# A change to a kernel

A Trainium2 kernel in Tile. Each change is traced through the code before it is run; then its result is given, and at the end why.

## The inputs

From the reference program:

~~~python
D_MODEL = 1024
BATCH = 1
SEQ = 1024
DEPTH = 2
N_MIXERS = 2
N_ATTN_LAYERS = (DEPTH + 1) // 2
N_POOL_LAYERS = DEPTH // 2
GRID_W = 64
EPS = 1e-6
HEAD_DIM = 64
N_HEADS = D_MODEL // HEAD_DIM
N_KV_HEADS = 4
GQA_GROUP = N_HEADS // N_KV_HEADS
Q_BLOCK = 128
ROPE_THETA = 10000.0
ROPE_PAIRS = HEAD_DIM // 4
QKV_DIM = (N_HEADS + 2 * N_KV_HEADS) * HEAD_DIM
POOL_WINDOWS = (2, 4, 8, 16)
N_POOL_GROUPS = len(POOL_WINDOWS)
POOL_GROUP_W = D_MODEL // N_POOL_GROUPS
MEM_LEN = 256
X_HEADS = 4
X_HEAD_DIM = D_MODEL // X_HEADS
D_FF = 2816
CONV_W = 3
kernel_name = "hybrid_axial_gqa_pool_encoder"
_drawn_inputs = setup_inputs
def setup_inputs(seed: int = 0) -> dict:
    key = jax.random.key(seed)
    ks = jax.random.split(key, 24)
    f32 = jnp.float32
    def nrm(k, shape, scale):
        return jax.random.normal(k, shape, f32) * scale
    def gain(k, shape):
        return 1.0 + 0.05 * jax.random.normal(k, shape, f32)
    na, nb = N_ATTN_LAYERS, N_POOL_LAYERS
    return {
        "x": nrm(ks[0], (BATCH, SEQ, D_MODEL), 1.0),
        "mem": nrm(ks[1], (BATCH, MEM_LEN, D_MODEL), 1.0),
        "attn_norm": gain(ks[2], (na, D_MODEL)),
        "attn_w_qkv": nrm(ks[3], (na, D_MODEL, QKV_DIM), D_MODEL ** -0.5),
        "attn_q_gain": gain(ks[4], (na, HEAD_DIM)),
        "attn_k_gain": gain(ks[5], (na, HEAD_DIM)),
        "attn_w_o": nrm(ks[6], (na, N_HEADS * HEAD_DIM, D_MODEL), (N_HEADS * HEAD_DIM) ** -0.5),
        "pool_norm": gain(ks[7], (nb, D_MODEL)),
        "pool_w": nrm(ks[8], (nb, N_POOL_GROUPS, POOL_GROUP_W, POOL_GROUP_W), POOL_GROUP_W ** -0.5),
        "pool_scale": gain(ks[9], (nb, D_MODEL)),
        "xattn_norm": gain(ks[10], (DEPTH, D_MODEL)),
        "mem_norm": gain(ks[11], (DEPTH, D_MODEL)),
        "xattn_w_q": nrm(ks[12], (DEPTH, D_MODEL, D_MODEL), D_MODEL ** -0.5),
        "xattn_w_kv": nrm(ks[13], (DEPTH, D_MODEL, 2 * D_MODEL), D_MODEL ** -0.5),
        "xattn_w_o": nrm(ks[14], (DEPTH, D_MODEL, D_MODEL), D_MODEL ** -0.5),
        "ffn_norm": gain(ks[15], (DEPTH, D_MODEL)),
        "ffn_w_up": nrm(ks[16], (DEPTH, D_MODEL, 2 * D_FF), D_MODEL ** -0.5),
        "ffn_conv_w": nrm(ks[17], (DEPTH, CONV_W, 2 * D_FF), CONV_W ** -0.5),
        "ffn_conv_b": nrm(ks[18], (DEPTH, 2 * D_FF), 0.02),
        "ffn_w_down": nrm(ks[19], (DEPTH, D_FF, D_MODEL), D_FF ** -0.5),
        "final_norm": gain(ks[20], (D_MODEL,)),
    }
def setup_inputs(seed=0):
    import zlib
    import numpy as np
    out = dict(_drawn_inputs(seed))
    spreads = {}
    factors = {'attn_norm': 8.0,
     'attn_q_gain': 8.0,
     'attn_k_gain': 8.0,
     'xattn_norm': 7.677,
     'mem_norm': 5.33,
     'ffn_conv_b': 9.59,
     'pool_norm': 3.791,
     'pool_scale': 3.934,
     'ffn_norm': 3.691}
    for name, (base, spread) in spreads.items():
        noise = np.random.default_rng([zlib.crc32(name.encode()), seed]).standard_normal(out[name].shape)
        drawn = base * np.exp(spread * noise) if base else spread * noise
        out[name] = __import__('jax').numpy.asarray(drawn.astype(out[name].dtype))
    for name, factor in factors.items():
        out[name] = (out[name] * factor).astype(out[name].dtype)
    return out
~~~

## The kernel

This version passes the check below. Parts that the changes do not touch are left out, as marked.

~~~python
from contextlib import ExitStack
from functools import partial
import numpy as np
import concourse.bass as bass
import concourse.tile as tile
from concourse import mybir
from concourse.masks import make_identity
F32 = mybir.dt.float32
F32R = mybir.dt.float32r
AF = mybir.ActivationFunctionType
OP = mybir.AluOpType
AX = mybir.AxisListType
P = 128
D = 1024
S = 1024
NT = S // P
NK = D // P
GRID_W = 64
EPS = 1e-6
HD = 64
NH = 16
NKV = 4
ROPE_THETA = 10000.0
ROPE_PAIRS = HD // 4
WINDOWS = (2, 4, 8, 16)
MEM = 256
XH = 4
XHD = D // XH
FF = 2816
NF = FF // P
PAD = 8
PIECE = P - 2 * PAD
NPIECE = -(-S // PIECE)
LAST = S - (NPIECE - 1) * PIECE
POOL_ORDER = ((0, "rest"), (2, "stage"), (3, "split"), (5, "norm"), (1, "fetch"), (10, "go"), (6, "split2"),
              (4, "stage2"), (12, "go2"), (4, "out"), (1, "scale"), (2, "mix"), (5, "turn"))
TA, E0, ES, EN = 0, 3, 2, 3
N_SLOTS = 20
def rope_tables():
    rows = S // GRID_W
    row = np.repeat(np.arange(rows, dtype=np.float32), GRID_W)
    col = np.tile(np.arange(GRID_W, dtype=np.float32), rows)
    inv = (np.float32(ROPE_THETA) ** (-np.arange(ROPE_PAIRS, dtype=np.float32) / np.float32(ROPE_PAIRS))).astype(np.float32)
    ang = np.stack([row[:, None] * inv, col[:, None] * inv], axis=1).astype(np.float32)
    c, s = np.cos(ang), np.sin(ang)
    cos = np.stack([c, c], axis=2).reshape(S, HD)
    sin = np.stack([-s, s], axis=2).reshape(S, HD)
    return np.ascontiguousarray(np.concatenate([cos, sin], axis=1).astype(np.float32))
def band_table():
    t = np.arange(S)
    parts = []
    for w in WINDOWS:
        lo, hi = np.clip(t - w // 2, 0, S), np.clip(t + w - w // 2, 0, S)
        inside = (t[:, None] >= lo[None, :]) & (t[:, None] < hi[None, :])
        b = inside / (hi - lo)[None, :].astype(np.float64) - np.eye(S)
        first, last = np.zeros((P, PIECE)), np.zeros((P, LAST))
        first[PAD:] = b[:P - PAD, :PIECE]
        last[:LAST + PAD] = b[S - LAST - PAD:, S - LAST:]
        parts += [b[PIECE - PAD:2 * PIECE + PAD, PIECE:2 * PIECE], first, last]
    return np.ascontiguousarray(np.concatenate(parts, axis=1).astype(np.float32))
def skewed(n, *stages):
    for step in range(n + max(lag for lag, _ in stages)):
        for lag, stage in stages:
            if 0 <= step - lag < n:
                stage(step - lag)
class Slots:
    def __init__(self, tiles):
        self.tiles = tiles
        self.freed = {(i, h): 0 for i in range(len(tiles)) for h in range(2)}
        self.clock = 0
    def whole(self):
        return [i for i in range(len(self.tiles)) if (i, 0) in self.freed and (i, 1) in self.freed]
    def get(self):
        i = min(self.whole(), key=lambda i: max(self.freed[i, 0], self.freed[i, 1]))
        del self.freed[i, 0], self.freed[i, 1]
        return i
    def put(self, *slots):
        self.put_half(*((i, h) for i in slots for h in range(2)))
    def get_half(self):
        h = min(self.freed, key=lambda h: (self.freed[h], (h[0], 1 - h[1]) in self.freed))
        del self.freed[h]
        return h
    def put_half(self, *hs):
        self.clock += 1
        for h in hs:
            self.freed[h] = self.clock
    def v(self, i, a):
        return self.tiles[i].rearrange("p (a b) -> p a b", a=a)
    def hv(self, h):
        return self.tiles[h[0]][:, h[1] * 1024:(h[1] + 1) * 1024]
class Seven:
    LO, HI = slice(0, 512), slice(512, 1024)
    def __init__(self, kn, w, columns, X, Xd, gain):
        self.kn, self.nc, self.R = kn, kn.nc, kn.R
        self.w, self.columns, self.X, self.Xd, self.gain = w, columns, X, Xd, gain
        self.H, self.raws, self.ops, self.bank, self.spare, self.ps, self.r = {}, {}, {}, {}, [], {}, {}
    def rows(self, t):
        self.nc.sync.dma_start(out=self.Xd[t * P:(t + 1) * P, :], in_=self.X[t])
        self.r[t] = self.kn.row_rstd(self.X[t])
    def norm(self, t):
        x = self.X[t]
        self.nc.vector.scalar_tensor_tensor(x, x, self.r.pop(t), self.gain, op0=OP.mult, op1=OP.mult)
    def turn(self, t):
        self.ps[t] = [self.kn.psB() for _ in range(2)]
        for b in range(NK):
            self.nc.tensor.transpose(self.ps[t][b // 4][:, b % 4 * P:(b % 4 + 1) * P],
                                     self.X[t][:, b * P:(b + 1) * P], self.kn.ident)
    def parts(self, name, t):
        if name not in self.H:
            self.H[name] = [self.R.get(), self.R.get()]
        return (self.R.v(s, 4)[:, :, t // 2 * P:(t // 2 + 1) * P] for s in self.H[name])
    def keep(self, name, t, src):
        self.kn.hi_lo(*self.parts(name, t), src.rearrange("p (a b) -> p a b", a=4))
    def late(self, name, t):
        lo, hi = self.LO, self.HI
        src = {"T2": self.X[t][:, hi], "T3": self.X[t][:, lo], "T4": self.X[t - 1][:, hi]}[name]
        self.keep(name, t, src)
    def sub(self, e, out, p, q):
        e.tensor_tensor(out=out, in0=p, in1=q, op=OP.subtract)
    def take1(self, t):
        nc, ps, lo, hi = self.nc, self.ps[t], self.LO, self.HI
        x, y = self.X[t - t % 2], self.X[t]
        nc.scalar.copy(y[:, lo], ps[0])
        if t % 2:
            self.sub(nc.vector, x[:, lo], ps[0], x[:, lo])
            self.sub(nc.vector, y[:, hi], ps[1], x[:, lo])
            self.sub(nc.vector, y[:, lo], ps[1], y[:, lo])
    def take2(self, t):
        nc, ps, lo, hi = self.nc, self.ps.pop(t), self.LO, self.HI
        x, y = self.X[t - t % 2], self.X[t]
        if t % 2 == 0:
            nc.scalar.copy(y[:, hi], ps[1])
            self.keep("B11", t, ps[0])
            self.keep("B21", t, ps[1])
        else:
            self.keep("T1", t, x[:, lo])
            self.keep("B22", t, ps[1])
            if t < 4:
                self.fourth(nc.gpsimd, t)
    def fourth(self, e, t):
        x, y, hi = self.X[t - 1], self.X[t], self.HI
        self.sub(e, x[:, hi], x[:, hi], y[:, hi])
    def load(self, f, js=(0, 1)):
        tiles = self.raws.setdefault(f, [])
        more = len(js) if js == (0,) else 4 - len(tiles)
        tiles.extend(self.spare.pop(0) if self.spare else self.kn.scr() for _ in range(more))
        for j in js:
            c = self.columns(f)[j]
            src = self.w[:, c:c + P].rearrange("(k p) n -> p k n", p=P)
            self.nc.sync.dma_start(out=tiles[j].rearrange("p (k n) -> p k n", k=NK), in_=src)
    def blocks(self, f):
        names = (("A11", "A12"), ("A21", "A22"), ("S1", "S2"), ("S3", "S4"))
        return {n: r[:, h * 512:(h + 1) * 512] for r, pair in zip(self.raws[f], names) for h, n in enumerate(pair)}
    def sums(self, f, *which):
        b = self.blocks(f)
        how = {"S1": ("A21", "A22", OP.add), "S2": ("S1", "A11", OP.subtract), "S4": ("A12", "S2", OP.subtract),
               "S3": ("A11", "A21", OP.subtract)}
        for n in which:
            p, q, op = how[n]
            self.nc.vector.tensor_tensor(out=b[n], in0=b[p], in1=b[q], op=op)
    def halves(self, h):
        return self.R.hv(h)[:, :512], self.R.hv(h)[:, 512:]
    def split(self, f, *names):
        for name in names:
            h = self.ops[f, name] = self.R.get_half()
            self.kn.hi_lo(*self.halves(h), self.blocks(f)[name])
    def product(self, f, left, right, out, start):
        R = self.R
        ah, al = (x.rearrange("p (k n) -> p k n", k=4) for x in self.halves(self.ops[f, left]))
        bh, bl = (R.v(s, 4) for s in self.H[right])
        for k in range(4):
            self.kn.mm3(out, ah[:, k], al[:, k], bh[:, k], bl[:, k], start and k == 0, k == 3, not start)
        R.put_half(self.ops.pop((f, left)))
    @staticmethod
    def half(u, h):
        return u.rearrange("p (t h c) -> p h t c", h=2, c=P)[:, h]
    def put(self, u, h, p):
        self.nc.scalar.copy(self.half(u, h), p.rearrange("p (t c) -> p t c", c=P))
    def add(self, u, h, p):
        u = self.half(u, h)
        self.nc.vector.tensor_tensor(out=u, in0=p.rearrange("p (t c) -> p t c", c=P), in1=u, op=OP.add)
    def p2(self, f):
        x = self.kn.psA()[:, :512]
        self.product(f, "A12", "B21", x, True)
        u = self.bank[f] = {"g": self.kn.scr()}
        return lambda: self.put(u["g"], 0, x)
    def p1(self, f):
        u = self.bank[f]
        z = u["z"] = self.kn.psB()
        self.product(f, "A11", "B11", z, True)
        return lambda: self.add(u["g"], 0, z)
    def p5(self, f):
        u = self.bank[f]
        y = u["y"] = self.kn.psB()
        self.product(f, "S1", "T1", y, True)
        u["v"] = self.kn.scr()
        return lambda: self.put(u["v"], 1, y)
    def p6(self, f):
        u = self.bank[f]
        self.product(f, "S2", "T2", u["z"], False)
        return lambda: self.put(u["g"], 1, u["z"])
    def p3(self, f):
        u = self.bank[f]
        self.product(f, "S4", "B22", u["y"], False)
        return lambda: self.add(u["g"], 1, u["y"])
    def p7(self, f):
        u = self.bank[f]
        self.product(f, "S3", "T3", u["z"], False)
        return lambda: self.add(u["v"], 1, u["z"])
    def p4(self, f):
        u = self.bank[f]
        self.product(f, "A22", "T4", u["z"], False)
        return lambda: self.put(u["v"], 0, u["z"])
    def begin(self, gemm, add, free, between, gate):
        late, split = self.late, self.split
# ... lines 216 to 238 left out
        read = {2: self.p2(0), 1: self.p1(0)}
# ... lines 240 to 244 left out
        read[2], read[0], read[5] = self.p2(1), self.p1(1), self.p5(0)
# ... lines 246 to 250 left out
        read[6] = self.p6(0)
# ... lines 252 to 256 left out
        read[3] = self.p3(0)
# ... lines 258 to 266 left out
        read[7] = self.p7(0)
# ... lines 268 to 274 left out
        read[4] = self.p4(0)
        self.sums(1, "S1")
        split(1, "S1")
        read[5] = self.p5(1)
# ... lines 279 to 285 left out
        read[5]()
    def done(self, f):
        self.spare.extend(self.raws.pop(f)[1 if f == 1 else 0:])
class Kernel:
    def __init__(self, ctx, tc, a, out):
        self.ctx, self.tc, self.nc, self.a, self.out = ctx, tc, tc.nc, a, out
        pool = lambda name, **k: ctx.enter_context(tc.tile_pool(name=name, bufs=1, **k))
        self.cst = pool("cst")
        self.rp = pool("rslots")
        self.fp = pool("fp")
        self.st = pool("st")
        self.R = Slots([self.rp.tile([P, 2048], F32R, name=f"R{i}") for i in range(N_SLOTS)])
        nc = self.nc
        self.ident = self.cst.tile([P, P], F32, name="ident")
        make_identity(nc, self.ident)
        self.mh = self.cst.tile([P, 8], F32, name="mh")
        nc.vector.memset(self.mh, -0.5)
    def psA(self):
        return self.ps.tile([P, 1024], F32, name="pA", bufs=self.banks[0])
    def psB(self):
        return self.ps.tile([P, 512], F32, name="pB", bufs=self.banks[1])
    def psum(self, name, *banks):
        self.banks = banks
        self.ps = self.tc.tile_pool(name=name, bufs=1, space=bass.MemoryType.PSUM, reuse_waits="tile")
        return self.ps
    def scr(self):
        return self.fp.tile([P, 1024], F32, name="scr", bufs=6)
    def stat(self, n, name):
        return self.st.tile([P, n], F32, name=name, bufs=4)
    def hi_lo(self, hi, lo, src, scale=None):
        nc = self.nc
        if scale is None:
            nc.scalar.activation(hi, src, AF.Copy)
            nc.vector.tensor_tensor(out=lo, in0=src, in1=hi.bitcast(F32), op=OP.subtract)
        else:
            nc.scalar.activation(hi, src, AF.Copy, scale=scale)
            nc.vector.scalar_tensor_tensor(lo, src, scale, hi.bitcast(F32), op0=OP.mult, op1=OP.subtract)
    def load_w(self, hi, lo, src, a):
        rv = self.scr().rearrange("p (a b) -> p a b", a=a)
        self.nc.sync.dma_start(out=rv, in_=src)
        self.hi_lo(hi, lo, rv)
    def load_piece(self, w, c0, slots):
        src = w[:, c0:c0 + 256].rearrange("(k p) n -> p k n", p=P)
        h, l = (self.R_(s).rearrange("p (a b) -> p a b", a=8) for s in slots)
        for g in range(2):
            self.load_w(h[:, 4 * g:4 * g + 4], l[:, 4 * g:4 * g + 4], src[:, 4 * g:4 * g + 4, :], 4)
    def stage_piece(self, w, c0, slots, gs=(0, 1)):
        src = w[:, c0:c0 + 256].rearrange("(k p) n -> p k n", p=P)
        h, l = (self.R_(s).rearrange("p (a b) -> p a b", a=8) for s in slots)
        parts = []
        for g in gs:
            raw = self.scr().rearrange("p (a b) -> p a b", a=4)
            self.nc.sync.dma_start(out=raw, in_=src[:, 4 * g:4 * g + 4, :])
            parts.append(lambda raw=raw, g=g: self.hi_lo(h[:, 4 * g:4 * g + 4], l[:, 4 * g:4 * g + 4], raw))
        return parts
    def R_(self, s):
        return self.R.tiles[s] if isinstance(s, int) else s
    def load_rows(self, w, n):
        slots = [self.R.get() for _ in range(4)]
        src = w[:, n * 512:(n + 1) * 512].rearrange("(k p) n -> p k n", p=P)
        for g in range(2):
            h, l = (self.R.v(s, 4) for s in slots[2 * g:2 * g + 2])
            for k in range(2):
                self.load_w(h[:, 2 * k:2 * k + 2], l[:, 2 * k:2 * k + 2],
                            src[:, 4 * g + 2 * k:4 * g + 2 * k + 2, :], 2)
        return slots
    def bcast(self, row):
        t = self.scr()
        n = row.shape[0]
        self.nc.sync.dma_start(out=t[:, :n], in_=bass.AP(tensor=row.tensor, offset=row.offset, ap=[[0, P], [1, n]]))
        return t[:, :n]
    def rstd(self, ss, n, width):
        nc = self.nc
        m = ss.shape[0]
        ms = self.stat(n, "ms")[:m]
        nc.gpsimd.tensor_scalar(ms, ss, 1.0 / width, EPS, op0=OP.mult, op1=OP.add)
        r = self.stat(n, "rs")[:m]
        nc.gpsimd.tensor_tensor(out=r, in0=ms, in1=self.mh[:m, :n], op=OP.pow)
        return r
    def row_rstd(self, x, junk=None):
        ss = self.stat(1, "ss")[:x.shape[0]]
        junk = self.psA() if junk is None else junk
        self.nc.scalar.activation(junk, x, AF.Square, accum_out=ss)
        return self.rstd(ss, 1, D)
    def normed(self, x, gain, dst):
        r = self.row_rstd(x, None if x is dst else dst)
        self.nc.vector.scalar_tensor_tensor(dst, x, r, gain, op0=OP.mult, op1=OP.mult)
    def transposed(self, src, put):
        for g in range(2):
            p = self.psB().rearrange("p (a b) -> p a b", a=4)
            for k in range(4):
                b = 4 * g + k
                self.nc.tensor.transpose(p[:, k, :], src[:, b * P:(b + 1) * P], self.ident)
            put(g, p)
    def mm3(self, out, ah, al, bh, bl, start, stop, more=False):
        mm = partial(self.nc.tensor.matmul, skip_group_check=more)
        mm(out, ah, bh, start=start, stop=False)
        mm(out, ah, bl, start=False, stop=False)
        mm(out, al, bh, start=False, stop=stop)
    def put_T(self, slots, t):
        def put(g, p):
            h, l = (self.R.v(s, 4)[:, :, (t % 4) * P:(t % 4 + 1) * P] for s in slots[2 * g:2 * g + 2])
            self.hi_lo(h, l, p)
        return put
    def blk(self, slots, k, cols):
        h, l = slots[2 * (k // 4):2 * (k // 4) + 2]
        return self.R.v(h, 4)[:, k % 4, cols], self.R.v(l, 4)[:, k % 4, cols]
    def project(self, w, lhs, X, norm, free, ahead):
        ws = None
        go = []
        for n in range(2):
            ws = self.load_rows(w, n)
            def gemm(t):
                p = self.psB()
                for k in range(NK):
                    self.mm3(p, *lhs(t, k), *self.blk(ws, k, slice(0, 512)), k == 0, k == NK - 1)
                x = X[t][:, n * 512:(n + 1) * 512]
                self.nc.vector.tensor_tensor(out=x, in0=p, in1=x, op=OP.add)
                if n:
                    norm[0](t)
                    free(t)
                    if t == NT - 3:
                        go.append(ahead())
            def turn(t):
                if t == NT - 1:
                    go[0]()
                norm[1](t)
            skewed(NT, (0, gemm), *([(1, turn)] if n else []))
            self.R.put(*ws)
    def norm_into(self, X, gain):
        hT, hs = [], {}
        def first(t):
            hs[t] = self.scr()
            self.normed(X[t], gain, hs[t])
        def second(t):
            if t % 4 == 0:
                hT.append([self.R.get() for _ in range(4)])
            self.transposed(hs.pop(t), self.put_T(hT[t // 4], t))
        return (first, second), hT
    def attention(self):
        nc, R, a, tc = self.nc, self.R, self.a, self.tc
        w = a["attn_w_qkv"][0]
        xin = a["x"][0]
        K = [[R.get() for _ in range(2)] for _ in range(2)]
        V = [R.get() for _ in range(2)]
        units = [(j, hh, i) for j in range(NT // 2) for hh in range(NH) for i in range(2)]
        Q, prs, OT, sums = {}, {}, [], {}
        def scores(u):
            if u in prs:
# ... lines 435 to 453 left out
        def early(u):
            if u < EN:
                scores(u)
        with tc.tile_pool(name="qk", bufs=1, reuse_waits="tile") as qk, self.psum("psq", 1, 6) as self.ps:
            T = [qk.tile([P, 2048], F32R, name=f"T{i}") for i in range(2)]
            wk, wv, w0 = [T[0], T[1]], [R.get(), R.get()], [R.get(), R.get()]
            gain = None
            tabs = {}
            def tables():
                tab = qk.tile([P, NT, 2, HD], F32, name="tab")
                nc.sync.dma_start(out=tab.rearrange("p t i c -> p t (i c)"),
                                  in_=a["rope"].rearrange("(t p) c -> p t c", p=P))
                gq = self.cst.tile([P, HD], F32, name="gq")
                gk = self.cst.tile([P, HD], F32, name="gk")
# ... lines 468 to 471 left out
                for dst, g in ((tk, gk), (tab, gq)):
                    nc.gpsimd.tensor_tensor(out=dst[:, :, 0], in0=tab[:, :, 0],
                                            in1=g[:, None, :].to_broadcast([P, NT, HD]), op=OP.mult)
                    d6, t6 = (x[:, :, 1].rearrange("p t (x i c) -> p t x i c", x=2, i=2) for x in (dst, tab))
                    g4 = g.rearrange("p (x i c) -> p x i c", x=2, i=2)
                    for x in range(2):
                        for i in range(2):
                            nc.gpsimd.tensor_tensor(out=d6[:, :, x, i], in0=t6[:, :, x, i],
                                                    in1=g4[:, None, x, 1 - i].to_broadcast([P, NT, ROPE_PAIRS]),
                                                    op=OP.mult)
                tabs["k"], tabs["q"] = tk, tab
            hT = [[R.get() for _ in range(4)] for _ in range(2)]
            def lhs(t):
                return lambda k: self.blk(hT[t // 4], k, slice((t % 4) * P, (t % 4 + 1) * P))
            def piece_gemm(p, t, ws):
                wh, wl = (self.R_(s).rearrange("p (a b) -> p a b", a=8) for s in ws)
                for k in range(NK):
                    ah, al = lhs(t)(k)
                    self.mm3(p, ah, al, wh[:, k], wl[:, k], k == 0, k == NK - 1)
            def head_rstd(p):
                ss = self.stat(4, "ss4")
                sq = qk.tile([P, 256], F32, name="sq", bufs=2)
                nc.scalar.activation(sq, p, AF.Square)
                nc.vector.tensor_reduce(ss, sq.rearrange("p (h c) -> p h c", h=4), axis=AX.X, op=OP.add)
                return self.rstd(ss, 4, HD)
            def roped(p, r, tab, t):
                qn = qk.tile([P, 256], F32, name="qn", bufs=2)
                q3 = qn.rearrange("p (h c) -> p h c", h=4)
                nc.vector.tensor_tensor(out=q3, in0=p.rearrange("p (h c) -> p h c", h=4),
                                        in1=r[:, :, None].to_broadcast([P, 4, HD]), op=OP.mult)
                b = qk.tile([P, 256], F32, name="rb", bufs=2)
                q5 = qn.rearrange("p (h x i c) -> p h x i c", h=4, x=2, i=2)
                b5 = b.rearrange("p (h x i c) -> p h x i c", h=4, x=2, i=2)
                s5 = tab[:, t, 1].rearrange("p (x i c) -> p x i c", x=2, i=2)
                for i in range(2):
                    nc.vector.tensor_tensor(out=b5[:, :, :, i, :], in0=q5[:, :, :, 1 - i, :],
                                            in1=s5[:, None, :, i, :].to_broadcast([P, 4, 2, ROPE_PAIRS]), op=OP.mult)
                nc.vector.tensor_tensor(out=q3, in0=q3, in1=tab[:, t, 0][:, None, :].to_broadcast([P, 4, HD]), op=OP.mult)
                nc.gpsimd.tensor_tensor(out=qn, in0=qn, in1=b, op=OP.add)
                return q3
            def split_k(kr, half):
                kst = R.hv(half)[:, :768].rearrange("p (h i c) -> p h i c", h=4, i=3)
                nc.scalar.activation(kst[:, :, 0:3:2], kr[:, :, None, :].to_broadcast([P, 4, 2, HD]), AF.Copy)
                nc.vector.tensor_tensor(out=kst[:, :, 1], in0=kr, in1=kst[:, :, 0].bitcast(F32), op=OP.subtract)
                return kst
            def turn_k(kst, t):
                for i in range(2):
                    p = self.psB().rearrange("p (a b) -> p a b", a=4)
                    for h in range(4):
                        nc.tensor.transpose(p[:, h, :], kst[:, h, i:i + 2].rearrange("p a b -> p (a b)").bitcast(F32),
                                            self.ident)
                    o = R.v(K[i][t // 4], 4)[:, :, (t % 4) * P:(t % 4 + 1) * P]
                    (nc.vector.tensor_copy if i else nc.scalar.copy)(o, p)
            def split_q(q3):
                qst = qk.tile([P, 4, 2 * HD], F32R, name="qst", bufs=3)
                self.hi_lo(qst[:, :, :HD], qst[:, :, HD:], q3)
                return qst
            def turn_q(qst, t, slot):
                p = self.psB().rearrange("p (a b) -> p a b", a=4)
                for h in range(4):
                    nc.tensor.transpose(p[:, h, :], qst[:, h, :].bitcast(F32), self.ident)
                nc.scalar.copy(R.v(slot, 4)[:, :, (t % 4) * P:(t % 4 + 1) * P], p)
            sets = {(0, 0): w0}
            order = [(half, g) for half in range(2) for g in range(NKV)]
            items = [None] * NT + [(half, g, t) for half, g in order for t in range(4 * half, 4 * half + 4)]
            hs, ps, rs, turned = {}, {}, {}, {}
            kst = [R.get_half() for _ in range(2)]
            def load(i):
                hs[i] = self.scr()
                nc.sync.dma_start(out=hs[i], in_=xin[i * P:(i + 1) * P, :])
            def prepare(i):
                if i < NT:
                    self.normed(hs[i], gain, hs[i])
            def turn_h(i):
                if i < NT:
                    self.transposed(hs.pop(i), self.put_T(hT[i // 4], i))
            def gemm(i):
# ... lines 549 to 559 left out
                if t % 4 == 0:
                    Q[g, half] = R.get()
                piece_gemm(p[:, :256], t, ws)
                rs[i] = head_rstd(p[:, :256])
                if t % 4 == 3:
                    if ws is w0:
                        R.put(*w0)
                    if g == NKV - 1:
                        R.put(*hT[half])
            def rope(i):
                t = i if i < NT else items[i][2]
                turned[i] = roped(ps.pop(i)[:, :256], rs.pop(i), tabs["k" if i < NT else "q"], t)
            def split(i):
                turned[i] = split_k(turned[i], kst[i % 2]) if i < NT else split_q(turned[i])
            def turn(i):
                if i < NT:
                    turn_k(turned.pop(i), i)
                    if i == NT - 1:
                        R.put_half(*kst)
                else:
                    half, g, t = items[i]
                    turn_q(turned.pop(i), t, Q[g, half])
            def piece(n):
                sets[order[n]] = w0 if n == 0 else wk if n % 2 else wv
                return self.stage_piece(w, order[n][1] * 256, sets[order[n]])
            def step(i):
                for lag, stage in ((3, split), (2, rope)):
                    if 0 <= i - lag < len(items):
                        stage(i - lag)
# ... lines 589 to 594 left out
                if 0 <= i < NT - 3:
                    load(i + 3)
                prepare(i + 2)
                if i == 0:
# ... lines 599 to 606 left out
            with tc.manual_schedule():
                load(0)
                gain = self.bcast(a["attn_norm"][0])
                prepare(0)
                k0, k1 = self.stage_piece(w, NH * HD, wk)
                k0()
                load(1)
                k1()
                turn_h(0)
# ... lines 616 to 618 left out
                v1()
                load(2)
                for i in range(len(items) + TA):
                    step(i)
# ... lines 623 to 626 left out
        with tc.tile_pool(name="at", bufs=1, reuse_waits="tile") as at:
            PT = [[at.tile([P, 2048], F32R, name=f"PT{i}{j}") for j in range(2)] for i in range(2)]
            def parts(u):
                return (x.rearrange("p (a b) -> p a b", a=8) for x in PT[u // 2 % 2])
            def turn_p(u):
                ph, pl = parts(u)
                c = slice(u % 2 * P, (u % 2 + 1) * P)
                self.transposed(prs.pop(u), lambda g, p: self.hi_lo(ph[:, 4 * g:4 * g + 4, c], pl[:, 4 * g:4 * g + 4, c], p))
            def values(u):
# ... lines 636 to 639 left out
                if hh == 0:
                    OT.append([R.get(), R.get()])
                ph, pl = parts(u)
                o = self.psB()[:, :256]
# ... lines 644 to 647 left out
                if hh % 2 == 0:
                    sums[0] = at.tile([P, 256], F32, name="osum", bufs=2)
                oo = sums[0][(hh % 2) * HD:(hh % 2 + 1) * HD]
                nc.scalar.copy(oo, o[HD:])
                nc.vector.tensor_tensor(out=oo, in0=o[:HD], in1=oo, op=OP.add)
                if hh % 2:
                    hi, lo = (R.v(x, 8)[:, hh // 2] for x in OT[j])
                    nc.gpsimd.tensor_scalar(hi, sums[0], 1.0, 1.0, op0=OP.mult, op1=OP.mult)
                    nc.gpsimd.tensor_tensor(out=lo, in0=sums[0], in1=hi.bitcast(F32), op=OP.subtract)
                if hh % 4 == 3:
                    if j % 2:
# ... lines 659 to 662 left out
    def memory_T(self, i):
        nc, R = self.nc, self.R
        gain = self.bcast(self.a["mem_norm"][i])
        mT = [R.get(), R.get()]
        for t in range(MEM // P):
            h = self.scr()
            nc.sync.dma_start(out=h, in_=self.a["mem"][0][t * P:(t + 1) * P, :])
            self.normed(h, gain, h)
            def put(g, p, t=t):
                hi, lo = (R.v(s, 8)[:, 4 * g:4 * g + 4, t * P:(t + 1) * P] for s in mT)
                self.hi_lo(hi, lo, p)
            self.transposed(h, put)
        return mT
    def memory(self, i, mT):
        nc, R = self.nc, self.R
        w = self.a["xattn_w_kv"][i]
        kT, v = [R.get(), R.get()], [R.get(), R.get()]
        mh, ml = (R.v(s, 8) for s in mT)
        def part(c):
            ws = [R.get(), R.get()]
            self.load_piece(w, c * 256, ws)
            wh, wl = (R.v(s, 8) for s in ws)
            for m in range(2):
                p = self.psB()[:, :256]
                cols = slice(m * P, (m + 1) * P)
                for k in range(NK):
                    if c < 4:
                        self.mm3(p, wh[:, k, cols], wl[:, k, cols], mh[:, k], ml[:, k], k == 0, k == NK - 1)
                    else:
                        self.mm3(p, mh[:, k, cols], ml[:, k, cols], wh[:, k], wl[:, k], k == 0, k == NK - 1)
                if c < 4:
                    self.hi_lo(R.v(kT[0], 8)[:, 2 * c + m], R.v(kT[1], 8)[:, 2 * c + m], p)
                else:
                    cc = slice((c - 4) * 256, (c - 3) * 256)
                    self.hi_lo(R.v(v[0], 2)[:, m, cc], R.v(v[1], 2)[:, m, cc], p)
# ... lines 698 to 701 left out
    def cross_piece(self, i, c):
        ws = [self.R.get(), self.R.get()]
        self.load_piece(self.a["xattn_w_q"][i], c * 256, ws)
        return ws
    def cross_q(self, qT, c, half, ws, hT, ms=(0, 1)):
        R = self.R
        wh, wl = (R.v(s, 8) for s in ws)
        if not ms[0]:
            qT[c, half] = R.get()
        qv = R.tiles[qT[c, half]].rearrange("p (m i n) -> p m i n", m=2, i=2)
        for m in ms:
# ... lines 713 to 718 left out
    def cross(self, i, hT, qT, ws):
        nc, R = self.nc, self.R
        for c in range(XH):
# ... lines 722 to 725 left out
            for half in range(2):
                if (c, half) not in qT:
                    self.cross_q(qT, c, half, ws, hT)
                if c == XH - 1:
# ... lines 730 to 737 left out
        def scores(t):
# ... lines 739 to 748 left out
            pr = prs[t] = self.scr()
            p3 = pr.rearrange("p (h m) -> p h m", h=XH)
            rs = self.stat(4, "sum4")
            for h in range(XH):
                nc.scalar.activation(p3[:, h], s[:, h], AF.Exp, bias=nm[:, h:h + 1], accum_out=rs[:, h:h + 1])
            ri = self.stat(4, "inv4")
            nc.vector.reciprocal(ri, rs)
            for h in range(XH):
                nc.gpsimd.tensor_scalar(p3[:, h], p3[:, h], ri[:, h:h + 1], 1.0, op0=OP.mult, op1=OP.mult)
            if t % 4 == 3:
                R.put(*(qT[h, half] for h in range(XH)))
        def turn(t):
            if t < 2:
                PT[t] = [R.get() for _ in range(4)]
            self.transposed(prs.pop(t), self.put_T(PT[t % 2], t // 2))
        def values(half, ms):
            pt = PT[half]
            if not ms[0]:
                O.append([R.get() for _ in range(4)])
            o = O[half]
            for m in ms:
# ... lines 770 to 795 left out
    def conv_table(self, i):
        nc, a = self.nc, self.a
        cw = self.scr()
        c3 = cw[:2 * NF, :512].rearrange("p (j c) -> p j c", j=4)
        nc.sync.dma_start(out=c3[:, :3], in_=a["ffn_conv_w"][i].rearrange("j (f c) -> f j c", c=P))
        nc.sync.dma_start(out=c3[:, 3], in_=a["ffn_conv_b"][i].rearrange("(f c) -> f c", c=P))
        def turn():
            cp = self.psB()[:, :4 * 2 * NF].rearrange("p (j f) -> p j f", j=4)
            for j in range(4):
                nc.tensor.transpose(cp[:, j, :], c3[:, j, :], self.ident[:2 * NF, :2 * NF])
            self.cv = self.cst.tile([P, 4, 2 * NF], F32, name="conv")
            nc.vector.tensor_copy(self.cv, cp)
        return turn
    def ffn(self, i, w, lhs, X, free, late):
        nc, R, a = self.nc, self.R, self.a
        Xd = self.tc.dram_tile([S, D], F32, name=f"Xd{i}")
        U = Seven(self, a["ffn_w_up"][i], lambda f: (f * P, (NF + f) * P), X, Xd, self.bcast(a["ffn_norm"][i]))
        def gemm(n, t):
            ps[t] = self.psB()
            for k in range(NK):
                self.mm3(ps[t], *lhs(t, k), *self.blk(ws[n], k, slice(0, 512)), k == 0, k == NK - 1)
        def add(n, t):
            x = X[t][:, n * 512:(n + 1) * 512]
            nc.vector.tensor_tensor(out=x, in0=ps.pop(t), in1=x, op=OP.add)
        def freed(n, t):
            if t == NT - 1:
                R.put(*ws[n])
            if n:
                free(t)
# ... lines 825 to 827 left out
    def ffn_main(self, i, U, X, Xd, late, begin):
        nc, R = self.nc, self.R
        wd = self.a["ffn_w_down"][i]
        G = self.tc.dram_tile([FF, S], F32, name=f"G{i}")
        C = {}
        def taps(name, j):
            def centre(f):
                u, c = U.bank[f][name], self.scr()
                C[name, f] = c
                nc.scalar.activation(c, u, AF.Identity, scale=self.cv[:, 1, j + f:j + f + 1],
                                     bias=self.cv[:, 3, j + f:j + f + 1])
            def left(f):
                u, c = U.bank[f][name], C[name, f]
                nc.vector.scalar_tensor_tensor(c[:, 1:], u[:, :S - 1], self.cv[:, 0, j + f:j + f + 1], c[:, 1:],
                                               op0=OP.mult, op1=OP.add)
            def right(f):
                u, c = U.bank[f].pop(name), C[name, f]
                nc.vector.scalar_tensor_tensor(c[:, :S - 1], u[:, 1:], self.cv[:, 2, j + f:j + f + 1], c[:, :S - 1],
                                               op0=OP.mult, op1=OP.add)
            return centre, left, right
        G0, G1, G2 = taps("g", 0)
        V0, V1, V2 = taps("v", NF)
        def silu(f):
            nc.scalar.activation(C["g", f], C["g", f], AF.Silu)
        def gated(f):
            c = C.pop(("v", f))
            nc.vector.tensor_tensor(out=c, in0=c, in1=C.pop(("g", f)), op=OP.mult)
            nc.sync.dma_start(out=G[f * P:(f + 1) * P, :], in_=c)
        rounds = [list(range(f, min(f + 4, NF))) for f in range(0, NF, 4)]
        hl = {}
        def operand(kind, f):
            raw = self.scr()
            nc.sync.dma_start(out=raw, in_=(G if kind == "g" else wd)[f * P:(f + 1) * P, :])
            hs = hl[kind, f] = [R.get_half(), R.get_half()]
            self.hi_lo(R.hv(hs[0]), R.hv(hs[1]), raw)
        first = [(kind, f) for f in rounds[0] for kind in ("g", "d")]
        A12, A11, S1, S2, S4, S3, A22 = "A12", "A11", "S1", "S2", "S4", "S3", "A22"
        p2 = lambda f: U.p2(f + 1)
        def sums(n, *names):
            return lambda f: f + n < NF and U.sums(f + n, *names)
        def split(*names):
            return lambda f: f + 1 < NF and U.split(f + 1, *names)
        def ahead(f):
            if f == NF - 1:
                operand(*first.pop(0))
        def load(f):
            if f + 2 < NF:
                U.load(f + 2)
        def done(f):
            if f + 1 < NF:
                U.done(f + 1)
        def back(what):
            return lambda f: what(f - 1)
        steady = ((U.p1, load, back(V1), split(A12), ahead), (U.p5, back(V2), split(A11), ahead),
                  (U.p6, back(gated), split(S1), ahead), (U.p3, G0, split(S2), sums(1, S4, S3), ahead),
                  (U.p7, G1, split(S4), ahead), (p2, G2, split(S3), silu),
                  (U.p4, V0, split(A22), done, sums(2, S1, S2), ahead))
        second = ((U.p6, lambda f: U.split(f, S3, A22), lambda f: U.done(f), back(G1)),
                  (U.p3, back(G2), back(silu), back(V0), lambda f: U.sums(f + 1, S1, S2), split(A12)),
                  (U.p7, back(V1), G0, split(A11)), (p2, load, back(V2), lambda f: U.sums(f + 1, S4, S3), split(S1)),
                  (U.p4, G1, split(S2), back(gated), G2, silu, V0, split(S4, S3, A22), done, sums(2, S1, S2)))
        def pair(f, todo):
            for product, *then in todo:
                read = product(f) if product is not p2 or f + 1 < NF else lambda: None
                read()
                for what in then:
                    what(f)
        with self.tc.manual_schedule():
            begin((lambda: G0(0),))
            pair(1, second)
            for f in range(2, NF - 1):
                pair(f, steady)
        pair(NF - 1, steady)
        V1(NF - 1)
        V2(NF - 1)
        gated(NF - 1)
        for s in U.H.values():
            R.put(*s)
        free = list(U.spare)
        for t in range(NT):
            X[t] = free[t]
            nc.sync.dma_start(out=X[t], in_=Xd[t * P:(t + 1) * P, :])
        while first:
            operand(*first.pop(0))
        def down(t, fs):
            for n in range(2):
                p = self.psB()
                for k, f in enumerate(fs):
                    gh, gl = (R.hv(h)[:, t * P:(t + 1) * P] for h in hl["g", f])
                    dh, dl = (R.hv(h)[:, n * 512:(n + 1) * 512] for h in hl["d", f])
                    self.mm3(p, gh, gl, dh, dl, k == 0, k == len(fs) - 1)
                x = X[t][:, n * 512:(n + 1) * 512]
                nc.vector.tensor_tensor(out=x, in0=p, in1=x, op=OP.add)
        def free_round(fs):
            for f in fs:
                for kind in "gd":
                    R.put_half(*hl.pop((kind, f)))
        for r, fs in enumerate(rounds[:-1]):
            nxt = [(kind, f) for f in rounds[r + 1] for kind in ("g", "d")]
            if r == len(rounds) - 2:
                late()
            for t in range(NT):
                if nxt:
                    operand(*nxt.pop(0))
                down(t, fs)
            free_round(fs)
        return lambda t: down(t, rounds[-1]), lambda: free_round(rounds[-1])
    def pool_weights(self):
        nc, R, a = self.nc, self.R, self.a
        g8 = self.scr()
        nc.sync.dma_start(out=g8[:NK, :P], in_=a["pool_norm"][0].rearrange("(k p) -> k p", p=P))
        gp = self.psB()[:, :NK]
        nc.tensor.transpose(gp, g8[:NK, :P], self.ident[:NK, :NK])
        gain = self.st.tile([P, NK], F32, name="pgain")
        nc.vector.tensor_copy(gain, gp)
        sc = self.bcast(a["pool_scale"][0]).rearrange("p (g c) -> p g c", g=4)
        wp = [R.get(), R.get()]
        wsrc = a["pool_w"][0].rearrange("g (k p) c -> p (g k) c", p=P)
        for g in range(2):
# ... lines 947 to 955 left out
        return wp, band
    def pool_mixer(self, X, wp, band, before, done, ready):
        nc, R, a = self.nc, self.R, self.a
        wh, wl = (R.v(s, 8) for s in wp)
# ... lines 960 to 962 left out
        def fetch(j):
            y = Y[j] = self.scr()
            n0, n1 = j * PIECE - PAD, min(j * PIECE + PIECE + PAD, S)
            for t in range(max(n0, 0) // P, (n1 - 1) // P + 1):
                c0, c1 = max(n0, t * P, 0), min(n1, (t + 1) * P)
                nc.sync.dma_start(out=y[c0 - n0:c1 - n0], in_=X[t][c0 - t * P:c1 - t * P])
            if j == 0:
                nc.sync.dma_start(out=y[:PAD], in_=X[0][:PAD])
        def rows(j):
            return PAD + LAST if j == NPIECE - 1 else P
        def scale(j):
            y = Y[j][:rows(j)]
            junk = R.get_half()
            rs = self.row_rstd(y, R.hv(junk)[:rows(j)])
            R.put_half(junk)
            nc.scalar.activation(y, y, AF.Copy, scale=rs)
        def mix(j):
            p = self.psA().rearrange("p (c n) -> p c n", c=NK)
            c0, n = {0: (PIECE, PIECE), NPIECE - 1: (2 * PIECE, LAST)}.get(j, (0, PIECE))
            y = Y.pop(j)[:rows(j)]
            for c in range(NK):
                nc.tensor.matmul(p[:, c, :n], y[:, c * P:(c + 1) * P], band[:rows(j), c // 2, c0:c0 + n],
                                 start=True, stop=True)
            for t in range(j * PIECE // P, (j * PIECE + n - 1) // P + 1):
                if t not in mT:
                    mT[t] = [R.get_half(), R.get_half()]
                c0, c1 = max(j * PIECE, t * P), min(j * PIECE + n, (t + 1) * P)
                h, l = (R.hv(x).rearrange("p (c n) -> p c n", c=NK)[:, :, c0 - t * P:c1 - t * P] for x in mT[t])
                self.hi_lo(h, l, p[:, :, c0 - j * PIECE:c1 - j * PIECE])
        def out(t):
            p = self.psA()
            m = mT.pop(t)
            for g in range(4):
                for k in range(2):
                    b = 2 * g + k
                    ah, al = (R.hv(h)[:, b * P:(b + 1) * P] for h in m)
                    self.mm3(p[:, g * 256:(g + 1) * 256], ah, al, wh[:, b], wl[:, b], k == 0, k == 1)
            nc.vector.tensor_tensor(out=X[t], in0=p, in1=X[t], op=OP.add)
            R.put_half(*m)
        ws, parts = [], {}
        def load(g):
            if not g:
                ws.extend((R.get(), R.get()))
            parts[g], = self.stage_piece(a["xattn_w_q"][1], 0, ws, (g,))
        qT = {}
        ready["q"] = qT, ws
        def go(m):
            self.cross_q(qT, 0, 0, ws, hT, (m,))
        def rest(t):
            before(t)
            if t == NT - 1:
                done()
        stages = {"rest": rest, "fetch": fetch, "scale": scale, "mix": mix, "out": out, "norm": norm[0], "turn": norm[1],
                  "stage": lambda t: t == 0 and load(0), "split": lambda t: t == 0 and parts[0](),
                  "stage2": lambda t: t == 0 and load(1), "split2": lambda t: t == 0 and parts[1](),
                  "go": lambda t: t == 0 and go(0), "go2": lambda t: t == 0 and go(1)}
        with self.tc.manual_schedule():
            for step in range(NT + 8):
                for lag, stage in POOL_ORDER:
                    t = step - lag
                    if stage in ("fetch", "scale", "mix"):
                        last = NT - 1 if stage == "fetch" else NT
                        js = range(last, NPIECE) if t == last else range(t, t + 1) if t < last else []
                    else:
                        js = [t]
                    for j in js:
                        if 0 <= j < (NPIECE if stage in ("fetch", "scale", "mix") else NT):
                            stages[stage](j)
        R.put(*wp)
        return hT
    def run(self):
        nc, R, a = self.nc, self.R, self.a
        OT = self.attention()
        xp = self.ctx.enter_context(self.tc.tile_pool(name="xres", bufs=1, reuse_waits="tile"))
        X = [xp.tile([P, D], F32, name=f"X{t}") for t in range(NT)]
        for t in range(NT):
            nc.sync.dma_start(out=X[t], in_=a["x"][0][t * P:(t + 1) * P, :])
        def lhs(t, k):
            return (R.v(s, 8)[:, k, (t % 2) * P:(t % 2 + 1) * P] for s in OT[t // 2])
        def free(t):
            if t % 2:
                R.put(*OT[t // 2])
        ready = {}
        def cross_ahead(i, hT):
            ready["q"] = {}, self.cross_piece(i, 0)
            return lambda: self.cross_q(ready["q"][0], 0, 0, ready["q"][1], hT)
        norm, hT = self.norm_into(X, self.bcast(a["xattn_norm"][0]))
        self.project(a["attn_w_o"][0], lhs, X, norm, free, lambda: cross_ahead(0, hT))
        for i in range(2):
            O = self.cross(i, hT, *ready["q"])
            def lhs(t, k):
                return self.blk(O[t % 2], k, slice(t // 2 * P, (t // 2 + 1) * P))
            def free(t):
                if t >= NT - 2:
                    R.put(*O[t % 2])
            def late():
                if i == 0:
                    ready["pool"] = self.pool_weights()
            rest, done = self.ffn(i, a["xattn_w_o"][i], lhs, X, free, late)
            if i == 0:
                hT = self.pool_mixer(X, *ready["pool"], rest, done, ready)
            else:
                gain = self.bcast(a["final_norm"])
                def last(t):
                    h = self.scr()
                    r = self.row_rstd(X[t], h)
                    n = 2 if t == NT - 1 else 1
                    for g in range(n):
                        c = slice(g * D // n, (g + 1) * D // n)
                        nc.vector.scalar_tensor_tensor(h[:, c], X[t][:, c], r, gain[:, c], op0=OP.mult, op1=OP.mult)
                        nc.sync.dma_start(out=self.out[0][t * P:(t + 1) * P, c], in_=h[:, c])
                skewed(NT, (0, rest), (1, last))
_INS = ["x", "mem", "attn_norm", "attn_w_qkv", "attn_q_gain", "attn_k_gain", "attn_w_o", "pool_norm", "pool_w",
        "pool_scale", "xattn_norm", "mem_norm", "xattn_w_q", "xattn_w_kv", "xattn_w_o", "ffn_norm", "ffn_w_up",
        "ffn_conv_w", "ffn_conv_b", "ffn_w_down", "final_norm"]
def build(shapes):
    import concourse.bacc as bacc
    nc = bacc.Bacc("TRN2", target_bir_lowering=False, num_devices=1, dynamic_dma_scratch_size=1024)
    a = {n: nc.dram_tensor(f"in_{n}", s, F32, kind="ExternalInput").ap() for n, s in shapes.items()}
    out = nc.dram_tensor("out_0", (1, S, D), F32, kind="ExternalOutput").ap()
    with tile.TileContext(nc) as tc:
        with ExitStack() as ctx:
            Kernel(ctx, tc, a, out).run()
    return nc
def kernel(**inputs):
    from concourse.bass_utils import run_bass_kernel_spmd
    arrays = {n: np.ascontiguousarray(inputs[n]) for n in _INS}
    arrays["rope"] = rope_tables()
    arrays["band"] = band_table()
    nc = build({n: v.shape for n, v in arrays.items()})
    r = run_bass_kernel_spmd(nc, [{f"in_{n}": v for n, v in arrays.items()}], core_ids=[0])
    return r.results[0]["out_0"]
~~~

## The check

Each version is built for the chip and then run in the instruction-level simulator with its race detector on. The run must end, and the outputs must be finite and agree with the reference within bounds. A version can fail by a data race, a semaphore race, a deadlock, NaN or inf, wrong values, a read of memory that it has not written, or a refusal by the build. The simulator fills memory that was never written with NaN and refuses most reads of bytes that still belong to an earlier tile. Tile gives a tile its slot at its first write; tiles of one tag take their slots in the order in which the code first writes them, while other ready work may be reordered; a deadlock over slots is found when the kernel is built.

## Change 1, to the kernel above

~~~diff
--- before.py
+++ after.py
@@ -878,25 +878,34 @@
                 U.done(f + 1)
         def back(what):
             return lambda f: what(f - 1)
-        steady = ((U.p1, load, back(V1), split(A12), ahead), (U.p5, back(V2), split(A11), ahead),
-                  (U.p6, back(gated), split(S1), ahead), (U.p3, G0, split(S2), sums(1, S4, S3), ahead),
-                  (U.p7, G1, split(S4), ahead), (p2, G2, split(S3), silu),
-                  (U.p4, V0, split(A22), done, sums(2, S1, S2), ahead))
-        second = ((U.p6, lambda f: U.split(f, S3, A22), lambda f: U.done(f), back(G1)),
-                  (U.p3, back(G2), back(silu), back(V0), lambda f: U.sums(f + 1, S1, S2), split(A12)),
-                  (U.p7, back(V1), G0, split(A11)), (p2, load, back(V2), lambda f: U.sums(f + 1, S4, S3), split(S1)),
-                  (U.p4, G1, split(S2), back(gated), G2, silu, V0, split(S4, S3, A22), done, sums(2, S1, S2)))
+        here = lambda *names: lambda f: U.split(f, *names)
+        read = None
+        steady = ((U.p1, load, split(A12), ahead, back(V1), read), (U.p5, split(A11), ahead, back(V2), read),
+                  (U.p6, split(S1), ahead, back(gated), read), (U.p3, split(S2), sums(1, S4, S3), ahead, read, G0),
+                  (U.p7, split(S4), ahead, read, G1), (p2, split(S3), G2, read, silu),
+                  (U.p4, split(A22), done, ahead, sums(2, S1, S2), read, V0))
+        second = ((U.p6, here(S3, A22), lambda f: U.done(f), back(G1), read),
+                  (U.p3, split(A12), back(G2), back(silu), back(V0), read),
+                  (U.p7, split(A11), back(V1), read, G0),
+                  (p2, load, sums(1, S1), split(S1), back(V2), read),
+                  (U.p4, sums(1, S2), split(S2), back(gated), read, V0))
+        third = ((U.p1, load, sums(0, S4), here(S4), back(G1), read), (U.p5, sums(0, S3), here(S3), back(G2), read, back(silu)),
+                 (U.p6, here(A22), lambda f: U.done(f), back(V1), read), (U.p3, split(A12), back(V2), read, G0),
+                 (U.p7, split(A11), back(gated), read, G1), (p2, sums(1, S1), split(S1), G2, read, silu),
+                 (U.p4, sums(1, S2), split(S2), read, V0))
+        fourth = ((U.p1, load, sums(0, S4), here(S4), back(V1), read), (U.p5, sums(0, S3), here(S3), back(V2), read),
+                  (U.p6, here(A22), lambda f: U.done(f), split(A12), back(gated), read), (U.p3, split(A11), sums(1, S1, S2), read, G0),
+                  (U.p7, split(S1, S2), read, G1), (p2, sums(1, S4, S3), split(S4), G2, read, silu),
+                  (U.p4, split(S3, A22), done, sums(2, S1, S2), read, V0))
         def pair(f, todo):
             for product, *then in todo:
-                read = product(f) if product is not p2 or f + 1 < NF else lambda: None
-                read()
+                reading = product(f) if product is not p2 or f + 1 < NF else lambda: None
                 for what in then:
-                    what(f)
+                    what(f) if what else reading()
         with self.tc.manual_schedule():
             begin((lambda: G0(0),))
-            pair(1, second)
-            for f in range(2, NF - 1):
-                pair(f, steady)
+            for f in range(1, NF - 1):
+                pair(f, {1: second, 2: third, 3: fourth}.get(f, steady))
         pair(NF - 1, steady)
         V1(NF - 1)
         V2(NF - 1)
~~~

### Trace

1. Hunk list, one hunk.
 - `here` splits round f itself.
 - `read = None` is a marker that moves the PSUM reading inside each step. `pair` calls `reading()` where it meets the marker.
 - `steady` gets reordered entries with the same products.
 - `second` no longer has `done`, nor its `sums(2, S1, S2)`.
 - `third` (f=2) and `fourth` (f=3) are new.
 - The buffers touched are `U.raws`, `U.spare`, tag `scr` (6 slots of 4 KiB), R half slots, PSUM `pA`/`pB`, and `U.bank`/`C`.

2. Does `pair` call every reading once? Each tuple in `second`, `third`, `fourth` and `steady` holds one `read`, and `what(f) if what else reading()` maps None to it. `here` and `sums` results are functions and so truthy. Inside `pair` the name is `reading`, so the outer `read` stays None. For f = NF-1 = 21, `p2` gives the empty lambda. This closes.

3. Is each operand split before its product? Round 2:
 - A12 is split at round 1's p3 step and used by `p2(2)` two steps later.
 - A11 is split at p7, for `p1(2)`.
 - S1 is split at the p2 step, for `p5(2)`.
 - S2 is split at p4, for `p6(2)`.
 - S4 comes from `sums(0, S4), here(S4)` in third's p1 step, before p3.
 - S3 is split at p5, before p7, and A22 at p6, before p4.

 Round 3: third splits A12, A11, S1 and S2, and fourth does S4, S3 and A22. Round 4: fourth splits A12 at p6, A11 at p3, S1 and S2 at p7, S4 at p2, and S3 and A22 at p4. All seven operands are present for each round.

4. Do the sums read what still exists? `S4 = A12 - S2` for round 2 needs S2 in the raw tile, made by `sums(1, S2)` in round 1 and overwritten by nothing since. Blocks A11|A12, A21|A22, S1|S2 and S3|S4 are separate halves. `U.done(2)` comes after `here(S3, ...)` and `here(A22)`. Round 1's S3 and A22 are split by `here(S3, A22)` before `U.done(1)`, as the old entry did. Values are in order.

5. Are the delayed taps in order? For f=1: G0 is in second's p7 step and V0 in its p4. G1 is `back(G1)` in third's p1, G2 and silu in its p5, V1 in p6, V2 in p3, gated in p7. `back(silu)` follows the marker in p5 and precedes gated. For f=2: G0, G1, G2 and silu are in third at p3, p7 and p2, V0 at p4, and fourth's p1, p5 and p6 hold V1, V2 and gated. No tap is lost.

6. Who supplies tiles to `load`? `tiles.extend(self.spare.pop(0) if self.spare else self.kn.scr() ...)` takes four per round. Raw tiles return only through `done`.
 - Old: at f=1, `load(3)`, then `done` gave `U.done(2)`; at f=2, `load(4)`. Only two rounds were live, 8 tiles.
 - New: `second` has no `done`, so raws[2] (4) and raws[3] (4) are both live when third's first entry runs `load`, which is `U.load(4)`. raws[2] returns only at third's p6, through `U.done(f)`.
 - Three rounds are therefore live: 12 tiles.

7. Could the spare list hold four more? `begin` is partly left out, so the total must be bounded from elsewhere. SBUF holds 20 R tiles at 8 KiB (160), eight X tiles at 4 KiB (32) and six `scr` (24): 216 KiB of 224 before constants. Another four 4 KiB tiles do not fit, so anything beyond the eight X tiles must be `scr` slots. The passing steady round needs, at its p5 put, g(f), v(f), v(f-1), C g(f-1) and C v(f-1): five `scr` tiles. At most one `scr` can thus be held in the raw set, giving a total of 9 at most. `load(4)` then finds at most one spare tile and calls `scr()` at least three times.

8. Slots by hand at third's start, with total 8. Live `scr` tiles are g(1) (taps G1, G2 pending), C g(1), v(1), C v(1) and g(2), put at second's p2 step. That is five of six. A slot is taken at first write, so the two DMAs of `load(4)` need slots now and the two S tiles need theirs only at the `sums` that first write each of them.
 - DMA j=0 takes the sixth slot.
 - DMA j=1 waits for g(1). `back(G2)` in the p5 step is its last reader, and comes before that step's marker, so this one is met.
 - The p5 reading is `put(u["v"], 1, y)`, the first write of v(2). Live: g(2), C g(1), v(1), C v(1), raws[4][0], raws[4][1]. That is six of six.

9. Who could free a slot for v(2)? v(1) is released after V2(1) in the p3 step, C g(1) and C v(1) after `gated` in the p7 step. The put sits on ScalarE, a strict FIFO queue in the Trainium skill's page on PSUM. Behind it stands the `activation` of `here(A22)`. The VectorE `subtract` of that split needs its result and stands ahead of V1(1) and V2(1) in the written order, which `manual_schedule` is taken to keep. So the put waits for V2(1), V2(1) for the subtract, the subtract for the ScalarE copy, and that copy for the put. This is a cycle.

10. With a total of 9, does it differ? One raw tile comes from spare and five slots rotate, all live. The j=1 DMA takes g(1)'s slot after G2(1), and v(2) meets the same wait.

11. Would a freer order escape? The `scr` tiles of raws[4] go into `spare` and are used again by later rounds, and even become candidates for `X[t] = free[t]`. Their last access is far later. Once fourth's `sums(1, S1, S2)` and `sums(1, S4, S3)` write the S tiles, four slots are held and two rotate. V0(f) alone needs v(f), C v(f) and the live C g(f), three tiles. No order satisfies this.

12. Remaining places. R half slots: the new tables postpone several round splits, and each product returns its half, so the demand does not rise above the old early splitting. PSUM: readings sit after some splits, but z is read before the next product into z is issued (`pair` finishes the step first). These close.

13. Weighing. Operand order, block contents and PSUM reads hold. The raw set grows from 8 to 12 tiles while only six `scr` slots stand behind it. The forecast is that the build finds a slot deadlock in round 2 at v(2), and on any other order a little later.

Verdict before the run: it deadlocks (chance of passing: 6 in 100).

### Result

The version deadlocked.

~~~text
DeadlockException: Deadlock detected!
Tile scr_10629 (needed by I-10634, InstTensorCopy from kernel.py::178) is waiting for a slot of tag 'scr' (without tag= or offset=, a tile's tag is its name) of pool 'fp' (bufs=6); all of that tag's slots are held by scr_10484, scr_10549, scr_10564, scr_10590, scr_10605, scr_10606.
If the tiles on a line above must be live at the same time, raise bufs= for their tag or give some of them another tag.
  line 1101, in kernel: nc = build({n: v.shape for n, v in arrays.items()})
  line 1092, in build: with tile.TileContext(nc) as tc:
~~~

## Trying a fix

Steps 6, 8 and 9 found this: at line 178 scr_10629 is v(2), and scr_10605 and scr_10606 are the A tiles of `load(4)`. `fourth` repeats it with `load(5)`. Each `load` must follow its round's `U.done(f)`, which restores four spare tiles.

~~~diff
--- before.py
+++ after.py
@@ -890,10 +890,10 @@
                   (p2, load, sums(1, S1), split(S1), back(V2), read),
                   (U.p4, sums(1, S2), split(S2), back(gated), read, V0))
-        third = ((U.p1, load, sums(0, S4), here(S4), back(G1), read), (U.p5, sums(0, S3), here(S3), back(G2), read, back(silu)),
-                 (U.p6, here(A22), lambda f: U.done(f), back(V1), read), (U.p3, split(A12), back(V2), read, G0),
+        third = ((U.p1, sums(0, S4), here(S4), back(G1), read), (U.p5, sums(0, S3), here(S3), back(G2), read, back(silu)),
+                 (U.p6, here(A22), lambda f: U.done(f), load, back(V1), read), (U.p3, split(A12), back(V2), read, G0),
                  (U.p7, split(A11), back(gated), read, G1), (p2, sums(1, S1), split(S1), G2, read, silu),
                  (U.p4, sums(1, S2), split(S2), read, V0))
-        fourth = ((U.p1, load, sums(0, S4), here(S4), back(V1), read), (U.p5, sums(0, S3), here(S3), back(V2), read),
-                  (U.p6, here(A22), lambda f: U.done(f), split(A12), back(gated), read), (U.p3, split(A11), sums(1, S1, S2), read, G0),
+        fourth = ((U.p1, sums(0, S4), here(S4), back(V1), read), (U.p5, sums(0, S3), here(S3), back(V2), read),
+                  (U.p6, here(A22), lambda f: U.done(f), load, split(A12), back(gated), read), (U.p3, split(A11), sums(1, S1, S2), read, G0),
                   (U.p7, split(S1, S2), read, G1), (p2, sums(1, S4, S3), split(S4), G2, read, silu),
                   (U.p4, split(S3, A22), done, sums(2, S1, S2), read, V0))
~~~

With both loads after `done`, two raw sets of four are live, and no raw tile needs a `scr` slot. Rounds 2 and 3 then peak at five taps and gate tiles of six. `load(4)` still precedes `split(A12)` of round 4, and `load(5)` precedes `sums(2, S1, S2)`. The load's second DMA (j=1) now waits for the A22 split, which stands before it. The remaining risk is a fault in later rounds or in the unprinted part of `begin` that the deadlock hid. Chance of passing: 88 in 100.

The patched version passed the check.

The run confirms that eight raw tiles suffice with both loads after `U.done(f)`; no run tested the `fourth` hunk alone, and the patched version was not run on a chip. The try says that `done` restores four tiles for each load. At f = 1 it restores three, by `[1 if f == 1 else 0:]`. The try also says that `fourth` repeats the fault. That holds only once `load(4)` is moved: in change 1 as written, `load(5)` would find the four tiles that `U.done(2)` returned, though three rounds would again be live. The peak of five holds for round 2. In the written order round 3 peaks at four, because `back(V2)` stands before the put of v(3). The patch cures the fault and keeps the new splits and markers. It gives up two steps of lead for `load(4)` and `load(5)`. The code shows no other place to mend.

## Why change 1 failed

The rule that decides is that a tile takes its slot at its first write, and the slot comes free only after the last use of its earlier tile. `load` falls back from `self.spare` to `self.kn.scr()` without a limit, so raw tiles can take slots that the taps rotate through.

Before the change, `done` in the p4 step of `second` ran `U.done(2)` ahead of `load(4)`, so the load found four spare tiles.

On a chip. The build stops while the instructions are being ordered, so no program exists and nothing reaches a chip.

The trace in hindsight. The forecast was right, by the real cause. Step 6 decided it, and steps 8 and 9 named the blocked write and the order behind it.

Step 7 left a total of 8 or 9 because `begin` is partly left out. The tile ids, counted back from the blocked put, fit 8 with nothing in `spare`, so step 10's branch likely did not occur. Step 9 took it that `manual_schedule` keeps the written order, and the result fits. Step 11's claim for any order was not run. Step 12 asserted without a count that R half slot demand does not rise; the patched version keeps those splits and passes, so this was harmless. No second fault showed.

To carry over. When a change delays the release of recycled tiles, count how many rounds are live at each later load, and check whether a fallback such as `scr()` silently takes slots from a tag that other work rotates through.
